# A change to a kernel

A Trainium2 kernel in Tile. Each change is traced through the code before it is run; then its result is given, and at the end why.

## The inputs

From the reference program:

~~~python
D_MODEL = 1024
BATCH = 1
SEQ = 1024
DEPTH = 1
CHUNK = 64
CONV_WIDTH = 3
CONV_DIM = D_MODEL // 2
CONV_GROUPS = 8
RET_HEADS = 4
RET_DIM = D_MODEL - CONV_DIM
RET_HEAD_DIM = RET_DIM // RET_HEADS
MIX_DIM = CONV_DIM + RET_DIM
IN_DIM = 3 * CONV_DIM + 4 * RET_DIM
D_FF = 4 * D_MODEL
ROPE_BASE = 10000.0
DECAY_OFFSET = 5.0
EPS = 1e-6
N_MOD = 6
A_HEADS = 8
A_HEAD_DIM = 64
A_WIDTH = A_HEADS * A_HEAD_DIM
IDX_HEADS = 4
IDX_DIM = 64
TOPK_MAX = 256
B_HEADS = 8
B_NOPE_DIM = 64
B_ROPE_DIM = 32
B_QK_DIM = B_NOPE_DIM + B_ROPE_DIM
B_V_DIM = 64
B_WIDTH = B_HEADS * B_V_DIM
Q_LORA = 256
KV_LORA = 128
ROPE_THETA = 10000.0
REL_BUCKETS = 32
REL_MAX_DIST = 128
N_BRANCHES = 2
D_FF_2 = 4 * D_MODEL
Q_BLOCK = 128
NEG_INF = -1e30
IN_SIZES = (A_WIDTH, A_HEAD_DIM, A_HEAD_DIM, IDX_HEADS * IDX_DIM, IDX_DIM, IDX_HEADS,
            Q_LORA, KV_LORA, B_ROPE_DIM, N_BRANCHES * D_MODEL)
D_IN = sum(IN_SIZES)
_drawn_inputs = setup_inputs
def setup_inputs(seed=0):
    out = dict(first_inputs(seed))
    for name, value in second_inputs(seed + 1).items():
        if name != "x":
            out[name + "_2"] = value
    return out
def setup_inputs(seed=0):
    import zlib
    import numpy as np
    out = dict(_drawn_inputs(seed))
    spreads = {}
    factors = {'b_ada': 2.948,
     'g_post_mix': 2.99,
     'g_pre_mlp': 3.041,
     'g_post_mlp': 3.231,
     'attn_norm_g_2': 6.442,
     'b_gate_2': 8.0,
     'q_latent_norm_g_2': 8.0,
     'kv_latent_norm_g_2': 8.0,
     'mlp_norm_g_2': 9.009,
     'final_norm_g_2': 7.423}
    for name, (base, spread) in spreads.items():
        noise = np.random.default_rng([zlib.crc32(name.encode()), seed]).standard_normal(out[name].shape)
        drawn = base * np.exp(spread * noise) if base else spread * noise
        out[name] = __import__('jax').numpy.asarray(drawn.astype(out[name].dtype))
    for name, factor in factors.items():
        out[name] = (out[name] * factor).astype(out[name].dtype)
    return out
~~~

## The kernel

This version passes the check below. Parts that the changes do not touch are left out, as marked.

~~~python
import math
from collections import deque
from contextlib import ExitStack
import numpy as np
import concourse.bass as bass
import concourse.tile as tile
from concourse import mybir
from concourse._compat import with_exitstack
F32 = mybir.dt.float32
F32R = mybir.dt.float32r
BF16 = mybir.dt.bfloat16
I32 = mybir.dt.int32
# ... lines 13 to 15 left out
P = 128
T = 512
D = 1024
EPS = 1e-6
def _short_parts(value, bits, count):
    parts, rest = [], value
    for _ in range(count - 1):
        m, e = math.frexp(rest)
        part = math.ldexp(math.floor(m * 2 ** bits), e - bits)
# ... lines 25 to 30 left out
FAST = 8 * D
GEN = QB_OFF[8]
NZ = 12
# ... lines 34 to 67 left out
    above = np.arange(P)[None, :] > np.arange(P)[:, None]
# ... lines 69 to 77 left out
        self.on = True
# ... lines 79 to 82 left out
        step = ap.ap[0][0] or 1
# ... lines 84 to 94 left out
        for _, k in out.ap[1:]:
# ... lines 96 to 153 left out
class Background:
# ... lines 155 to 157 left out
        self.held = 0
    def defer(self, fn, n=1):
        entry = [n, fn]
# ... lines 161 to 169 left out
    def add(self, gen, lane=0):
        self.lanes.setdefault(lane, deque()).append(gen)
        return gen
    def first(self, gen, lane=0):
        self.lanes.setdefault(lane, deque()).appendleft(gen)
        self.rest[lane] = 0
    def _step(self, lane):
        q = self.lanes[lane]
        while q:
            try:
                self.rest[lane] = next(q[0]) or 0
                return
            except StopIteration:
                q.popleft()
                self.rest[lane] = 0
    def tick(self, n=1):
        for _ in range(n):
# ... lines 187 to 209 left out
    def finish(self, gen=None):
        for lane, q in self.lanes.items():
            if gen is None and lane == 0 or gen is not None and gen in q:
                while q and (gen is None or gen in q):
                    self._step(lane)
class Plan:
    HOP, SAME = 0.16, 0.06
    class Step:
        __slots__ = ("engine", "dur", "rank", "fn", "needs", "takes", "frees", "end", "wait", "users", "n")
# ... lines 219 to 222 left out
    def step(self, engine, dur, rank, fn, needs=(), takes=(), frees=()):
        st = Plan.Step()
        st.engine, st.dur, st.rank, st.fn, st.takes, st.frees = engine, dur, rank, fn, takes, frees
        st.needs = [x for x in needs if x is not None]
        st.end, st.users, st.n = None, [], self.count
        st.wait = sum(x.end is None for x in st.needs)
        for x in st.needs:
            if x.end is None:
                x.users.append(st)
        self.count += 1
        self.left += 1
        if st.wait == 0:
            self.ready.append(st)
        return st
# ... lines 237 to 245 left out
    def run(self):
        while self.left:
# ... lines 248 to 266 left out
            for name in pick.frees:
                self.tokens[name].append(pick.end)
            pick.fn()
            for u in pick.users:
                u.wait -= 1
                if u.wait == 0:
                    self.ready.append(u)
class Stream:
    RAW, SPLIT = 3, 3
    class Entry:
        __slots__ = ("load", "steps", "after", "slot", "half")
    def __init__(self, m, split=3, slots=None):
        self.m, self.entries, self.split, self.slots = m, [], split, slots
        self.loads = self.splits = self.done = self.used = self.n_slots = 0
        self.parts, self.given, self.finished = {}, {}, set()
        self.rings = {}
        self.lo_engine = m.nc.vector
    def entry(self, steps, load=None, after=0, half=None):
        e = Stream.Entry()
        e.steps, e.load, e.after, e.half = steps, load, after, half
        if half != 1:
            self.n_slots += 1
        e.slot = self.n_slots - 1
        self.entries.append(e)
        return len(self.entries) - 1
    def ring(self, name, size, last):
        r = self.rings.setdefault(name, [])
        r.append(last)
        return r[-1 - size] + 1 if len(r) > size else 0
    def parts_of(self, raw, w):
        def steps(hi, lo):
            nc, engine = self.m.nc, self.lo_engine
            src = raw()
            return [lambda: nc.scalar.activation(hi[:, :w], src, AF.Copy),
                    lambda: engine.tensor_sub(lo[:, :w], src, hi[:, :w].bitcast(F32))]
        return steps
    def raw_tile(self):
        return self.m.sp.tile([P, D], F32, tag="wr", bufs=self.RAW, name="wr")
    def add(self, width, pieces):
        x = {}
        def load():
            raw = x["raw"] = self.raw_tile()
            for dst, src in pieces:
# ... lines 310 to 315 stand in the diff
        self.add(k * n, [(lambda raw: raw[:, :k * n].rearrange("p (k m) -> p k m", k=k), src)])
    def rows(self, w, r0, c0=0, n=D):
        self.add(n, [(lambda raw: raw[:, :n], w[r0:r0 + P, c0:c0 + n])])
# ... lines 319 to 331 left out
    def _split(self):
        m, i = self.m, self.splits
        hi, lo = self.slot_tiles(i)
        steps = deque(self.entries[i].steps(hi, lo))
        later = []
        def advance():
            steps.popleft()()
            if steps:
# ... lines 340 to 342 left out
            while self.done in self.finished:
                self.done += 1
            self.loads_ahead()
        def rest():
            while steps:
# ... lines 348 to 351 left out
    def loads_ahead(self, n=None):
        while self.loads < len(self.entries) and (n is None or self.loads < n):
# ... lines 354 to 370 left out
    def next(self, ahead=None):
        n = self.used + (ahead or 0)
        if not ahead:
            top = self.entries[self.used].slot + self.split
            n = self.used + 1
            while n < len(self.entries) and self.entries[n].slot < top:
                n += 1
        self.split_ahead(n)
        hi, lo, rest = self.parts.pop(self.used)
        self.used += 1
        rest()
        self.loads_ahead()
        return hi, lo
class Model:
    LEAD0 = 1.5
    PER, LATSQ = 1, 1
    def __init__(self, ctx, tc, a):
# ... lines 388 to 390 left out
        self.sp = ctx.enter_context(tc.tile_pool(name="sb", bufs=1))
        self.pp = ctx.enter_context(tc.tile_pool(name="ps", bufs=1, space=PSUM))
        self.dp = ctx.enter_context(tc.tile_pool(name="dr", bufs=1, space=bass.MemoryType.DRAM))
        ctx.enter_context(tc.manual_schedule())
        self.bg = Background(self.clock)
        self.ws = Stream(self)
# ... lines 397 to 399 left out
    def t2(self, dt=F32):
        return self.sp.tile([P, T], dt, tag="t2", bufs=8, name="t2")
    def t4(self, dt=F32):
        return self.sp.tile([P, 2 * T], dt, tag="t4", bufs=2, name="t4")
# ... lines 404 to 407 left out
    def ps(self):
        return self.pp.tile([P, T], F32, tag="ps", bufs=4, name="ps")
    def pd(self):
        return self.pp.tile([P, 2, T], F32, tag="pd", bufs=2, name="pd")
# ... lines 412 to 416 left out
    def unit(self, out, w, x, nk=8, m=P, ticks=1):
        for k in range(nk):
            if k % 2 == 1:
                self.bg.tick(ticks)
            s, r = slice(k * m, k * m + m), slice(k * T, k * T + T)
            self.mm3(out, w[0][:, s], w[1][:, s], x[0][:, r], x[1][:, r], k == 0, k == nk - 1)
# ... lines 423 to 428 left out
        for _ in range(3):
# ... lines 430 to 454 left out
    def sq_add(self, acc, src, first, engine=None):
# ... lines 456 to 462 left out
    def split(self, hi, lo, raw, n=2 * T):
# ... lines 464 to 565 left out
    def vectors(self, group, queue):
# ... lines 567 to 570 left out
        rows = self.sp.tile([P, P], F32, tag="t2", bufs=8, name="rows", padded_shape=[P, T])
# ... lines 572 to 575 left out
        cols = self.keep([P, n], name=f"cols{group}")
# ... lines 577 to 604 left out
        for i, src in enumerate((w, s, c)):
# ... lines 606 to 616 left out
        for H in range(2):
# ... lines 618 to 622 left out
        for H in range(2):
# ... lines 624 to 639 left out
        for part in _short_parts(2 * math.pi, 7, 5):
# ... lines 641 to 709 left out
    def x_turn(self, H, p, k, bs=range(4)):
# ... lines 711 to 726 left out
    def first_products(self, hA, begin_b):
        nc, ws, bg = self.nc, self.ws, self.bg
# ... lines 729 to 733 left out
        step = plan.step
# ... lines 735 to 793 left out
        for j in range(8):
# ... lines 795 to 815 left out
            for i in range(3):
                last = step("PE", 1.3 if j else 1.8, j, lambda j=j, i=i: products(j, (2 * i, 2 * i + 1)), [a, h, last])
# ... lines 818 to 834 left out
    def retention(self, q, k, v):
        nc = self.nc
        state = {}
        for H in range(2):
            ssp = self.tiny(16)
            for h in range(4):
# ... lines 841 to 845 left out
                for b in range(4):
                    n = T - b * P
                    c0 = h * D + H * T + b * P
# ... lines 849 to 865 left out
                if H == 0:
                    pk = self.ps()
                    for b in range(4):
                        c0 = h * D + b * P
# ... lines 870 to 883 left out
                qs = q[:, h * D + H * T:h * D + H * T + T]
# ... lines 885 to 893 left out
            for h in range(4):
                p = self.ps()
                self.rows_from(p, y[:, 4 * h:4 * h + 4])
                qs = q[:, h * D + H * T:h * D + H * T + T]
# ... lines 898 to 909 left out
        hi, lo = hl()
# ... lines 911 to 935 left out
        nc, ws = self.nc, self.ws
# ... lines 937 to 956 left out
        nc, ws, bg = self.nc, self.ws, self.bg
# ... lines 958 to 961 left out
            p = self.ps() if n % 6 < 4 else self.pp.tile([P, T], F32, tag="pd", bufs=2, name="pd", padded_shape=[P, 2 * T])
# ... lines 963 to 1011 left out
        def add(dst, op, d):
            nc.gpsimd.dma_start(as_pairs(dst), self.opd[:, self.OPS.index(op), 2 * d:2 * d + 2], accum_op=ALU.add)
# ... lines 1014 to 1039 left out
        nc, ws, bg, fs = self.nc, self.ws, self.bg, self.fs
# ... lines 1041 to 1098 left out
    def reload(self, H, ticks=0):
# ... lines 1100 to 1109 left out
    def pair(self):
        return self.U(F32R), self.U(F32R)
# ... lines 1112 to 1119 left out
        for H in range(2):
# ... lines 1121 to 1129 left out
        for _ in range(2):
# ... lines 1131 to 1133 left out
    def plan_mlp(self, w1, w2):
# ... lines 1135 to 1159 left out
                y["raw"] = s.raw_tile()
                nc.sync.dma_start(as_pairs(y["raw"]), block(r, c, d))
            s.entry(lambda hi, lo: steps(y["raw"])(hi, lo), load, s.ring("wr", s.RAW, len(s.entries)))
# ... lines 1163 to 1174 left out
        for d in range(8):
            def load(d=d):
                nc.sync.dma_start(as_pairs(kept("b", d)), block(1, 1, d))
            def steps(hi, lo, d=d):
                t = kept("t", d)
                return [lambda: sub(t, kept("b", d), t)] + parts(t)(hi, lo)
# ... lines 1181 to 1214 left out
        after = max(s.ring("wr", s.RAW, n + 4), s.ring("t4", 2, n + 4))
        s.entry(first, load, after, half=n % 2)
# ... lines 1217 to 1219 left out
        nc, a, ws = self.nc, self.a, self.ws
# ... lines 1221 to 1237 left out
        for _ in v0:
# ... lines 1239 to 1262 left out
        for _ in stats:
# ... lines 1264 to 1266 left out
    def block1(self):
        nc, a, bg, ws = self.nc, self.a, self.bg, self.ws
# ... lines 1269 to 1318 left out
        def values(H):
            h = (hA, hB)[H]
            pds = [self.pd(), self.pd()]
            for kk in range(4):
                w = ws.next()
# ... lines 1324 to 1345 left out
        for m in (6, 7):
            p = self.ps()
            self.unit(p, ws.next(), hA)
            put_raw(m, 0, p)
        pds = values(0)
        bg.finish(self.gB)
        v = self.U()
        put_values(0, pds)
        for m in range(8):
            p = self.ps()
            self.unit(p, ws.next(), hB)
            put_raw(m, 1, p)
        bg.flush()
        q, k = qk
        put_values(1, values(1))
        bg.finish(gR)
# ... lines 1362 to 1367 stand in the diff
        def parts(hl, src, i, H):
            for m in range(4):
                self.mix_part(hl, src, i, m, H)
                yield
        for part in range(4):
            if part == 3:
                bg.finish(ret)
                k = v = None
                mix.append(self.pair())
                bg.add(parts(mix[0], u, 0, 0))
            for m in range(4):
# ... lines 1379 to 1385 stand in the diff
                    nc.scalar.activation(um, pf, AF.Copy)
                elif part == 1:
                    nc.vector.tensor_mul(um, pf, um)
                elif part == 2:
                    cw = self.col["conv_w"]
                    t = self.t4()
# ... lines 1392 to 1397 left out
                else:
                    t = self.t4()
                    nc.scalar.activation(t, pf, AF.Silu)
# ... lines 1401 to 1406 stand in the diff
        bg.add(self.bias_table(), lane=2)
        mix.append(self.pair())
        bg.add(parts(mix[1], u, 0, 1))
        bg.add(parts(mix[1], q, 1, 1))
        xs, hs = [None, None], [None, None]
        xs[0] = self.reload(0)
        f, acc = self.out_proj(mix[0])
        bg.finish()
        def chain_a(f, acc):
            yield from self.chain_head(xs[0], f, acc, G1, None, 0)
            hs[0] = self.pair()
            yield from self.norm_mod(xs[0], self.Rw, A2, B2, *hs[0])
        def chain_b(f, acc):
            yield from self.chain_head(xs[1], f, acc, G1, nc.vector, 1)
            yield from self.norm_ops(xs[1], hs[0], self.Rw, A2, B2, ops)
        bg.finish(gD)
        gA = bg.add(chain_a(f, acc))
        xs[1] = self.reload(1)
        f, acc = self.out_proj(mix[1])
        mix = None
# ... lines 1427 to 1432 stand in the diff
        g_attn = self.col["attn_norm_g_2"]
        acc = [None, None]
# ... lines 1435 to 1448 left out
        def after_p3():
            def chain():
                yield from squares(0, 1)
                yield from self.chain_head(xs[0], self.outs[0], acc[0], G2, nc.vector)
                while not p7:
                    yield
                hs[0] = self.pair()
                yield from self.norm_mod(xs[0], self.Rw, g_attn, None, *hs[0])
# ... lines 1457 to 1460 left out
        def after_p7():
            p7.append(1)
            self.small = lambda: self.pd()[:, 0]
            xs[1] = self.reload(1, 5)
            bg.add(squares(1, 1), lane=1)
        self.down(False, {"P2": after_p2, "P3": after_p3, "P7": after_p7}, {"P7": before_p7, "P4": before_p4})
        bg.finish()
        while bg.lanes.get(1):
            bg._step(1)
        self.small = self.ps
        for j in range(4):
            c21 = self.place(1, 0, j)
            nc.vector.tensor_add(c21, self.last[j], c21)
            self.sq_add(acc[1], c21, False, nc.vector)
        self.last = None
# ... lines 1476 to 1479 left out
    def mix_part(self, hl, src, i, m, H):
        c0 = m * D + H * T
# ... lines 1482 to 1494 left out
        rb = self.sp.tile([P, P], F32, tag="t2", bufs=8, name="rb", padded_shape=[P, T])
# ... lines 1496 to 1511 left out
        src = bass.AP(tensor=tab.tensor, offset=tab.offset + 127, ap=[[1152, 8], [-1, P], [1, D]])
# ... lines 1513 to 1516 left out
        hi, lo, t = self.tiny(n), self.tiny(n), self.tiny(n)
# ... lines 1518 to 1545 left out
    def bias_general(self):
# ... lines 1547 to 1550 left out
        self.clock.on = False
        rv = nc.values_load(self.flag, min_val=0, max_val=1)
        self.flag_v = rv
        with self.tc.If(rv > 0):
# ... lines 1555 to 1568 left out
            for qbs in (range(7), range(7, 8)):
# ... lines 1570 to 1584 left out
                for h in range(8):
# ... lines 1586 to 1591 left out
                    c0 = FAST + h * GEN + o0
                    nc.gpsimd.dma_start(self.biasd[:, c0:c0 + n_all], acc[:, s])
        self.clock.on = True
    def plan2(self):
# ... lines 1596 to 1620 stand in the diff
            pieces = []
            for o, c, n, step in ((0, 0, 64, 64), (512, 64, 32, 32), (768, 80, 16, 32), (784, 64, 16, 32)):
                pieces.append((lambda raw, o=o, n=n, step=step:
                               bass.AP(tensor=raw.tensor, offset=raw.offset + o,
                                       ap=[raw.ap[0], [step, 8], [1, n]]), src[:, :, c:c + n]))
            s.add(D, pieces)
        src = a["w_ukv_2"].rearrange("p (h c) -> p h c", c=P)
        s.add(D, [(lambda raw: raw[:, 0:T].rearrange("p (h c) -> p h c", h=8), src[:, :, 0:64]),
                  (lambda raw: raw[:, T:D].rearrange("p (h c) -> p h c", h=8), src[:, :, 64:128])])
        for m in range(8):
            pieces = []
            for i, n in enumerate(("w_branch_a_2", "w_branch_b_2")):
                src = a[n][:, m * P:m * P + P].rearrange("(k p) m -> p k m", p=P)
                pieces.append((lambda raw, i=i: raw[:, i * T:i * T + T].rearrange("p (k m) -> p k m", k=4), src))
            s.add(D, pieces)
        for _ in range(2):
# ... lines 1637 to 1642 stand in the diff
        self.causal = self.keep([P, P], BF16, name="causal")
        nc.vector.tensor_scalar_mul(self.identb, self.ident, -1e30)
        t = self.t2()
# ... lines 1646 to 1652 left out
    def z_evac(self, kind, m, H, p):
        nc, bg = self.nc, self.bg
        c = slice(H * T, H * T + T)
        if kind == "iq":
            for e in range(2):
                s = slice((2 * m + e) * D + H * T, (2 * m + e) * D + H * T + T)
                src = p[64 * e:64 * e + 64]
                nc.scalar.activation(self.iqs[0:64, s], src, AF.Copy)
                nc.vector.tensor_sub(self.iqs[64:128, s], src, self.iqs[0:64, s].bitcast(F32))
        elif kind == "z2":
            zr = self.t2()
            nc.scalar.activation(zr[0:100], p[0:100], AF.Copy)
            lo = slice(D + H * T, D + H * T + T)
# ... lines 1666 to 1671 stand in the diff
            n = p.shape[-1]
            nc.scalar.activation(t[:, :n], p, AF.Sigmoid, bias=self.col["b_gate_2"][:, m:m + 1])
            dst = self.gates[:, m, c] if n == T else self.gates[:, m]
            bg.defer(lambda: nc.sync.dma_start(dst, t[:, :n]), 3)
        elif kind == "aq":
# ... lines 1677 to 1679 left out
        elif kind == "akv":
# ... lines 1681 to 1683 left out
    def key_rope(self, zr, H):
        nc = self.nc
        c = slice(H * T, H * T + T)
        kr = self.rope[64:96, 2 * D + H * T:2 * D + H * T + T]
# ... lines 1688 to 1690 left out
        nc.vector.tensor_mul(kr, zr[64:96], self.rope[64:96, c])
        t = self.t2()
        nc.vector.tensor_mul(t[64:96], p[0:32], self.rope[0:32, D + H * T:D + H * T + T])
# ... lines 1694 to 1713 left out
    def index_scores(self, qbs, per=1):
        nc = self.nc
        n_done = 0
        for qb in qbs:
            sc = self.score_tile(qb)
            n = P * (qb + 1)
            for c0 in range(0, n, T):
                w = min(T, n - c0)
                for h in range(4):
# ... lines 1723 to 1730 stand in the diff
                    if h == 0:
                        nc.vector.tensor_scalar_mul(sc[:, c0:c0 + w], r[:, :w], iw)
                    else:
                        nc.vector.scalar_tensor_tensor(sc[:, c0:c0 + w], r[:, :w], iw, sc[:, c0:c0 + w],
# ... lines 1735 to 1836 left out
        more, lo, hi, ti = lim[:, y], tmp[:, y], cnt[:, y], nxt[:, y]
# ... lines 1838 to 1842 left out
        nc.vector.tensor_scalar(more, lo, 65535.5, None, op0=ALU.is_gt)
# ... lines 1844 to 1872 left out
    def latents(self, raws, H):
        nc = self.nc
        for tiles, g, base in ((raws[0:2], self.col["q_latent_norm_g_2"], 0),
                               (raws[2:3], self.col["kv_latent_norm_g_2"], 2)):
            acc = self.acc_tile()
            for i, t in enumerate(tiles):
                self.sq_add(acc, t, i == 0, (None, nc.vector)[self.LATSQ])
            yield
            R = self.r_tile()
            yield from self.rstd_bcast(acc, P * len(tiles), R)
            for i, t in enumerate(tiles):
                s = slice((base + i) * D + H * T, (base + i) * D + H * T + T)
                nc.vector.scalar_tensor_tensor(t, t, g[:, i:i + 1], R, op0=ALU.mult, op1=ALU.mult)
                nc.scalar.activation(self.lat[0][:, s], t, AF.Copy)
                nc.vector.tensor_sub(self.lat[1][:, s], t, self.lat[0][:, s].bitcast(F32))
                yield
    def z_phase(self, xs, hs, f, acc, G2):
        nc, a, bg, ws = self.nc, self.a, self.bg, self.ws
        g_attn = self.col["attn_norm_g_2"]
        self.rope = self.U()
# ... lines 1893 to 1898 left out
        def start():
            yield from self.chain_head(xs[1], f, acc, G2, nc.vector)
            hs[1] = self.pair()
            yield from self.norm_mod(xs[1], self.Rw, g_attn, None, *hs[1])
# ... lines 1903 to 1906 left out
        for H in range(2):
            if H == 1:
                bg.finish(g0)
            for i in range(NZ):
                kind, m = (("iq", 0), ("iq", 1), ("z2", 0))[i] if i < 3 else ("g", i - 3)
                if i == 0 and H == 0:
                    self.iqs = self.U(F32R)
                if i == 2 and H == 0:
                    self.ik = self.U(F32R)
                w = ws.next()
                p = self.ps()
                self.unit(p[0:100] if kind == "z2" else p, w, hs[H], m=100 if kind == "z2" else P)
                r = self.z_evac(kind, m, H, p)
                if kind == "z2":
                    zrs[H] = r
                    bg.add(self.key_rope(r, H), lane=2)
# ... lines 1923 to 1929 left out
                    else:
# ... lines 1931 to 1933 left out
                        def topk():
                            mx = self.U()
                            self.mx = mx
                            self.mask = mx[:, 0:2112].bitcast(BF16)
# ... lines 1938 to 1961 stand in the diff
                p = self.ps()
                self.unit(p, w, hs[H])
                self.z_evac(kind, m, H, p)
        bg.flush()
        bg.finish()
        while bg.lanes[1]:
            bg._step(1)
        ws.lo_engine = nc.vector
    def g_pair(self, m, p):
        nc = self.nc
        t = self.t4()
# ... lines 1973 to 1979 left out
    def attention(self):
        buffers = {"pd": 2, "ps": 4, "t2": 8, "t4": 2}
# ... lines 1982 to 1985 left out
        cols = 36 * P
        def clock(c):
            n = min(int(c // cols), 15)
            return starts[n] + (c / cols - n) * per[n]
        self.qk_steps = {}
        self.inputs = {n: [] for n in range(16)}
# ... lines 1992 to 1994 left out
        self.y_last = self.last_a = self.last_b = None
        for n in range(16):
# ... lines 1997 to 2000 left out
            for p in self.PAIRS:
                c0 = c
                marks = []
                for qb in (2 * p, 2 * p + 1):
                    marks.append(self.front(clock(c), n, p, qb, marks))
                    c += P * (qb + 1)
                t0, t1 = (clock(x + 15 * P) + self.LAG for x in (c0, c))
                self.back(t0, n, p, (t1 - t0) / (p + 1), marks)
        ws = self.ws
        ws.lo_engine = self.nc.gpsimd
        self.branch_weights(starts[15])
        self.plan.run()
        ws.lo_engine = self.nc.vector
    def branch_weights(self, t):
        ws, step = self.ws, self.plan.step
# ... lines 2016 to 2022 left out
    def front(self, t, n, p, qb, marks):
        nc, step = self.nc, self.plan.step
# ... lines 2025 to 2029 left out
        def scores():
            x["lp"] = self.pd().rearrange("p a b -> p (a b)")[:, 0:w]
            (self.qk_mla if n < 8 else self.qk_dsa)(n % 8, qb, x["lp"])
        def top():
            if n < 8:
                nc.vector.reduce_max(s[:, 2:3], x["lp"], axis=mybir.AxisListType.X, negate=True)
            else:
                nc.vector.tensor_tensor_reduce(self.p_block(qb), x["lp"], self.bias_next(n - 8, qb)[:, 0:w], -1.0,
                                               3.0e38, op0=ALU.add, op1=ALU.min, accum_out=s[:, 2:3])
        def exp():
            dst = self.p_block(qb)
            if n < 8:
                nc.scalar.activation(dst, x["lp"], AF.Exp, bias=s[:, 2:3], accum_out=s[:, 0:1])
            else:
# ... lines 2044 to 2050 stand in the diff
        c = step("ACT", 0.83e-3 * w + 0.28, t + 1.0, exp, [b] + (needs if mla else []),
                 takes=take if mla else (), frees=("pd",) if mla else ())
        self.last_a, self.last_b = a, b
        self.qk_steps.setdefault(n, []).append(a)
        return {"exp": c, "s": s}
    def back(self, t, n, p, dt, marks):
        nc, step = self.nc, self.plan.step
# ... lines 2058 to 2064 left out
        def begin():
# ... lines 2066 to 2069 left out
            if e == 0 and p == self.PAIRS[0]:
                self.ys = self.t4()
# ... lines 2072 to 2113 left out
        last = None
        for k in range(p + 1):
# ... lines 2116 to 2121 left out
            last = step("PE", 0.44, t + k * dt + 1.2, lambda k=k: products(k), [c, last] + self.values[n],
# ... lines 2123 to 2130 left out
    def y_done(self, t, n, x):
        nc, step = self.nc, self.plan.step
        needs = self.y_steps[n // 2]
        if n < 8:
            self.yd_steps = getattr(self, "yd_steps", [])
            self.yd_steps.append(self.transfer(4.0, t, lambda: nc.gpsimd.dma_start(self.yd[:, n // 2], x["ys"]), needs,
                                               frees=("t4",)))
# ... lines 2138 to 2144 left out
        if n < 15:
            step("Pool", 2.4, t, lambda: low(nc.gpsimd), [a], frees=("t4",))
        else:
            step("DVE", 1.2, t, lambda: low(nc.vector), [a], frees=("t4",))
# ... lines 2149 to 2154 left out
    def qk_mla(self, h, qb, lp):
# ... lines 2156 to 2158 left out
        qs = slice(qb * P, qb * P + P)
        for c0 in range(0, n, T):
            w = min(T, n - c0)
            ks = slice(c0, c0 + w)
            diag = c0 + w == n
            self.mm3(lp[:, ks], qh[0:96, qs], ql[0:96, qs], kh[0:96, ks], kl[0:96, ks], True, not diag)
            if diag:
                nc.tensor.matmul(lp[:, n - P:n], self.identb, self.causal, start=False, stop=True)
# ... lines 2167 to 2169 left out
    def qk_dsa(self, h, qb, lp):
        nc = self.nc
        q = self.aqs[:, (h % 4) * D:(h % 4) * D + D]
        n = P * (qb + 1)
        qs = slice(qb * P, qb * P + P)
# ... lines 2175 to 2181 stand in the diff
                                 start=False, stop=True)
            elif c0 + w == n:
                nc.tensor.matmul(lp[:, n - P:n], self.identb, self.causal, start=False, stop=True)
    def v_dsa(self):
        v = self.ak[:, 2 * D:3 * D].rearrange("p (b c) -> p b c", b=8)
        return lambda j: v[:, j]
    def mla_begin(self):
        nc, ws = self.nc, self.ws
        self.yd = self.dp.tile([P, 4, D], F32, name="yd")
        self.qr = {}
        self.qk = [self.U(F32R) for _ in range(3)]
        self.vu = self.U(F32R)
        self.pb = self.U()
        self.wq = [ws.next(ahead=1), ws.next(ahead=1)]
        self.wkv = ws.next(ahead=1)
        kr = self.rope[64:96, 2 * D:3 * D]
        self.kr_steps = []
        for i in range(3):
            kh, kl = self.slot(i)[2:4]
            a = self.plan.step("ACT", 0.95, -20 + i, lambda kh=kh: nc.scalar.activation(kh[64:96], kr, AF.Copy))
            self.kr_steps.append(self.plan.step(
# ... lines 2203 to 2205 left out
    def q_rope(self, g, H):
        nc, step = self.nc, self.plan.step
        dst = self.qr[g] = self.rope[:, 3 * D:4 * D] if g == 0 else self.rope[:, 0:D]
        c = slice(H * T, H * T + T)
        x = {}
        def product(part):
            p = x[part] = self.ps()
            for k in range(2):
                s = slice(part + g * P, part + g * P + P)
                xs = slice(k * D + H * T, k * D + H * T + T)
                self.mm3(p, self.wq[k][0][:, s], self.wq[k][1][:, s], self.lat[0][:, xs], self.lat[1][:, xs],
                         k == 0, k == 1)
        def side():
            x["t"] = self.t2()
            nc.vector.scalar_tensor_tensor(x["t"], x[768], self.SC, self.rope[:, D + H * T:D + H * T + T],
# ... lines 2221 to 2230 left out
    def mla_inputs(self, n):
        starts = self.starts
        pair, e = n // 2, n % 2
# ... lines 2234 to 2243 left out
        rope = self.rope_rows(t + 4 - 6 * (e == 0), n, done)
        self.inputs[n] = [s for q in self.q_parts for s in q[e]] + [rope] + self.kr_steps
    def latent_product(self, t, pair, which, H, done):
        nc, step = self.nc, self.plan.step
# ... lines 2248 to 2276 left out
    def transfer(self, dur, t, fn, needs, takes=(), frees=()):
# ... lines 2278 to 2280 left out
        nc, step = self.nc, self.plan.step
# ... lines 2282 to 2290 left out
            nc.gpsimd.tensor_sub(ql[64:96], x["raw"][64:96], qh[64:96].bitcast(F32))
# ... lines 2292 to 2294 left out
    def latent_values(self, t, pair, c, done):
        nc, step = self.nc, self.plan.step
# ... lines 2297 to 2316 left out
        for e in range(2):
            b = step("ACT", 0.28, t, lambda e=e: high(e), [a])
            out.append(step("DVE", 0.34, t, lambda e=e: low(e), [b], frees=("ps",) if e else ()))
        return out
    def dsa_inputs(self, h):
        nc, step, starts = self.nc, self.plan.step, self.starts
# ... lines 2323 to 2326 left out
        def load():
            x["raw"] = self.t4()
# ... lines 2329 to 2332 left out
            nc.gpsimd.tensor_sub(self.aqs[64:128, s], x["raw"][0:64], self.aqs[0:64, s].bitcast(F32))
        t = starts[8 + h] - (20 if h < 2 else 12)
        a = self.transfer(3.2, t, load, self.qk_steps.get(8 + h - 4 if h >= 4 else 7 - 2 + (h > 1), [])
                 + [self.dsa_room], takes=("t4",))
        b = step("ACT", 0.95, t + 3, high, [a])
        c = step("Pool", 2.4, t + 3, low, [b], frees=("t4",))
        self.inputs[8 + h] = [c] + self.key_steps
# ... lines 2340 to 2343 left out
    def dsa_begin(self):
        nc, step, starts = self.nc, self.plan.step, self.starts
        x = {}
        def rooms():
# ... lines 2348 to 2350 left out
            self.ak = self.U(F32R)
            self.aqs = self.U(F32R)
        def load():
            x["raw"] = self.t4()
            nc.gpsimd.dma_start(x["raw"], self.akvd)
            self.bias_issue(3)
        def high(i):
# ... lines 2358 to 2363 stand in the diff
                nc.tensor.transpose(p[:, b], x["raw"][64:128, b * P:b * P + P], self.ident[64:128, 64:128])
        def v(lo):
            return self.ak[:, 2 * D:3 * D].rearrange("p (b c) -> p b c", b=8)[:, :, 64 * lo:64 * lo + 64]
# ... lines 2367 to 2370 left out
        t = starts[6]
        used = [s for q in self.q_parts for e in q for s in e] + self.values[7] + self.inputs[7]
        self.dsa_room = step(None, 0.0, t, rooms, used)
# ... lines 2374 to 2379 stand in the diff
        g = step(None, 0.0, t + 4, lambda: None, [b[1], c, d], frees=("t4",))
        self.key_steps = [f, g]
        def pairs():
            self.ya = self.pair()
            self.yb = self.pair()
        self.room = step(None, 0.0, starts[9], pairs, self.qk_steps[7] + self.y_steps[3])
    def yb_part(self, t, m, H):
        nc, step = self.nc, self.plan.step
# ... lines 2388 to 2396 left out
        a = self.transfer(3.2, t, load, [self.room, self.yd_steps[m]], takes=("t2",))
# ... lines 2398 to 2404 left out
    def bias_issue(self, ahead):
        nc = self.nc
        while self.bias_todo and len(self.bias_ready) < ahead:
# ... lines 2408 to 2416 left out
            self.bias_ready.append(((h, qb), t))
    def branches(self):
        nc, ws = self.nc, self.ws
# ... lines 2420 to 2475 left out
    def block2(self):
        nc, bg = self.nc, self.bg
        merged = self.branches()
        self.ya = self.yb = None
        xs, hs, xt = [self.reload(0), None], [None, None], [None, None]
# ... lines 2481 to 2500 left out
        hs = xs = None
# ... lines 2502 to 2544 left out
        def second_out():
            f, x = self.outs[1], xt[1]
            for b in range(4):
                c0, c1 = (slice(b * D + c * T, b * D + c * T + T) for c in range(2))
                nc.gpsimd.tensor_add(x[:, c1], x[:, c1], f[:, c1])
                nc.vector.tensor_add(x[:, c0], x[:, c0], f[:, c0])
# ... lines 2551 to 2555 left out
        bg.finish()
        self.finish_last(xt[1], self.last, ss[1], y[1], gf[0])
# ... lines 2558 to 2578 left out
            nc.sync.dma_start(o[:, 0:T], x[:, s])
    def run(self):
        self.biasd = self.dp.tile([P, FAST + 8 * GEN], F32, name="biasd")
# ... lines 2582 to 2587 stand in the diff
        self.z_phase(*self.block1())
        self.attention()
        self.block2()
# ... lines 2591 to 2595 left out
def kernel(**inputs):
# ... lines 2597 to 2600 left out
    inputs["vectors"] = pack_vectors(inputs)
    for name in ["vectors"] + _INS:
        v = np.ascontiguousarray(inputs[name])
# ... lines 2604 to 2606 left out
        aps[name] = nc.dram_tensor(f"in_{name}", v.shape, mybir.dt.from_np(v.dtype), kind="ExternalInput").ap()
    for name, v in CONSTS.items():
        arrays[f"const_{name}"] = v
        aps[name] = nc.dram_tensor(f"const_{name}", v.shape, mybir.dt.from_np(v.dtype), kind="ExternalInput").ap()
    aps["out"] = nc.dram_tensor("out", (D, D), F32, kind="ExternalOutput").ap()
# ... lines 2612 to 2615 left out
~~~

## The check

Each version is built for the chip and then run in the instruction-level simulator with its race detector on. The run must end, and the outputs must be finite and agree with the reference within bounds. A version can fail by a data race, a semaphore race, a deadlock, NaN or inf, wrong values, a read of memory that it has not written, or a refusal by the build. The simulator fills memory that was never written with NaN and refuses most reads of bytes that still belong to an earlier tile. Tile gives a tile its slot at its first write; tiles of one tag take their slots in the order in which the code first writes them, while other ready work may be reordered; a deadlock over slots is found when the kernel is built.

## Change 1, to the kernel above

~~~diff
--- before.py
+++ after.py
@@ -310,6 +310,11 @@
                 self.m.nc.sync.dma_start(dst(raw), src)
         after = self.ring("wr", self.RAW, len(self.entries))
         self.entry(self.parts_of(lambda: x["raw"][:, :width], width), load, after)
+    def parted(self, src, n):
+        def steps(hi, lo):
+            dma = self.m.nc.gpsimd.dma_start
+            return [lambda: dma(hi[:, :n], src[:, 1]), lambda: dma(lo[:, :n], src[:, 0])]
+        self.entry(steps)
     def cols(self, w, c0, n=P):
         k = w.shape[0] // P
         src = w[:, c0:c0 + n].rearrange("(k p) m -> p k m", p=P)
@@ -1362,6 +1367,7 @@
         bg.finish()
         bg.flush()
         gD = bg.add(ada_rest(), lane=2)
+        gS = [bg.add(self.part_slabs(e), lane=3 + e) for e in range(2)]
         ret = bg.add(self.retention(q, k, v))
         u = self.U()
         mix = []
@@ -1379,7 +1385,10 @@
                 w = ws.next()
                 p = self.pd()
                 self.unit(p[:, 0], w, hA)
+                self.slabs_held = part >= 2
                 self.unit(p[:, 1], w, hB)
+                while part >= 2 and self.slabs_open:
+                    bg._step(3 + min(self.slabs_open))
                 pf = p.rearrange("p a b -> p (a b)")
                 um = u[:, m * D:m * D + D]
                 if part == 0:
@@ -1401,6 +1410,7 @@
                     qm = q[:, m * D:m * D + D]
                     nc.vector.tensor_mul(qm, qm, t)
                     self.mix_part(mix[0], q, 1, m, 0)
+                self.slabs_held = False
         bg.finish()
         hA = hB = None
         bg.add(self.vectors(1, nc.scalar), lane=2)
@@ -1427,6 +1437,8 @@
         bg.finish(gA)
         ops = self.half_ops(hs[0])
         bg.add(chain_b(f, acc))
+        for g in gS:
+            bg.finish(g)
         self.up_first(hs[0])
         bg.finish()
         self.up_rest(ops)
@@ -1596,25 +1608,31 @@
         s, a = self.ws, self.a
         w = a["w_in_2"]
         IQ, IK, IW, CQ, CKV, KR, AK, AQ, GT = 640, 896, 960, 964, 1220, 1348, 512, 0, 1380
-        def z2():
-            pieces = []
-            for o, c, n in ((0, IK, 64), (64, KR, 32), (96, IW, 4)):
-                src = w[:, c:c + n].rearrange("(k p) m -> p k m", p=P)
-                pieces.append((lambda raw, o=o, n=n:
-                               raw[:, :800].rearrange("p (k m) -> p k m", k=8)[:, :, o:o + n], src))
-            s.add(800, pieces)
+        order = [("c", IQ), ("c", IQ + P), ("z", 0)] + [("c", GT + m * P) for m in range(NZ - 1)]
+        order += [("c", c) for c in (CQ, CQ + P, CKV)] + [("c", GT + m * P) for m in range(NZ - 1, 16)]
+        order += [("c", c) for c in (AK, AQ, AQ + P, AQ + 2 * P, AQ + 3 * P)]
+        self.slabs = []
+        for kind, c in order:
+            cs = [(0, c, P)] if kind == "c" else [(0, IK, 64), (64, KR, 32), (96, IW, 4)]
+            self.slabs.append((P if kind == "c" else 100,
+                               [(o, n, w[:, c:c + n].rearrange("(k p) m -> p k m", p=P)) for o, c, n in cs]))
+        def slab(i):
+            n = 8 * self.slabs[i][0]
+            s.parted(self.slabd[:, i, :, 0:n], n)
+        g, lat, last = 3 + NZ - 3, NZ + 2, len(order) - 5
         for _ in range(2):
-            s.cols(w, IQ)
-            s.cols(w, IQ + P)
-            z2()
-            for m in range(NZ - 3):
-                s.cols(w, GT + m * P)
-        for m in range(NZ - 3, 16):
-            s.cols(w, GT + m * P)
-        for cs in ((CQ, CQ + P, CKV), (AK, AQ, AQ + P, AQ + 2 * P, AQ + 3 * P)):
-            for _ in range(2):
-                for c in cs:
-                    s.cols(w, c)
+            for i in range(g):
+                slab(i)
+        for i in range(g, g + 2):
+            slab(i)
+        for _ in range(2):
+            for i in range(lat, lat + 3):
+                slab(i)
+        for i in range(lat + 3, last):
+            slab(i)
+        for _ in range(2):
+            for i in range(last, last + 5):
+                slab(i)
         wq = a["w_uq_2"]
         for k in range(2):
             src = wq[k * P:k * P + P].rearrange("p (h c) -> p h c", c=96)
@@ -1637,6 +1655,29 @@
             for m in range(8):
                 s.cols(a["w_out_2"], m * P)
         self.plan_mlp(a["w_ff1_2"], a["w_ff2_2"])
+    def part_slabs(self, e):
+        nc = self.nc
+        halves = [(i, h) for i in range(len(self.slabs)) for h in range(2)]
+        self.slabs_held, self.slabs_open = False, set()
+        for i, h in halves[e::2]:
+            w, pieces = self.slabs[i]
+            n = 4 * w
+            while self.slabs_held:
+                yield
+            self.slabs_open.add(e)
+            t = self.t4()
+            raw, hi = t[:, 0:n], t[:, T:T + n]
+            for o, m, src in pieces:
+                nc.sync.dma_start(raw.rearrange("p (k m) -> p k m", k=4)[:, :, o:o + m], src[:, 4 * h:4 * h + 4])
+            yield 2
+            nc.scalar.activation(hi.bitcast(F32R), raw, AF.Copy)
+            yield
+            nc.vector.tensor_sub(raw.bitcast(F32R), raw, hi)
+            yield
+            nc.sync.dma_start(self.slabd[:, i, :, n * h:n * h + n],
+                              t.rearrange("p (s m) -> p s m", s=2)[:, :, 0:n])
+            self.slabs_open.discard(e)
+            yield
     def consts2(self):
         nc, a = self.nc, self.a
         self.identb = self.keep([P, P], BF16, name="identb")
@@ -1666,6 +1707,7 @@
             nc.scalar.activation(self.ik[0:64, c], zr[0:64], AF.Copy)
             nc.scalar.activation(self.ik[64:128, c], zr[0:64], AF.Copy)
             nc.vector.tensor_sub(self.ik[0:64, lo], zr[0:64], self.ik[0:64, c].bitcast(F32))
+            nc.scalar.activation(self.ik[64:128, lo], self.ik[0:64, lo].bitcast(F32), AF.Copy)
             return zr
         elif kind == "g":
             t = self.t4()
@@ -1723,8 +1765,7 @@
                     p = self.ps()
                     s = slice(h * D + qb * P, h * D + qb * P + P)
                     nc.tensor.matmul(p[:, :w], self.iqs[:, s], self.ik[:, c0:c0 + w], start=True, stop=False)
-                    nc.tensor.matmul(p[:, :w], self.iqs[0:64, s], self.ik[0:64, D + c0:D + c0 + w],
-                                     start=False, stop=True)
+                    nc.tensor.matmul(p[:, :w], self.iqs[:, s], self.ik[:, D + c0:D + c0 + w], start=False, stop=True)
                     r = self.t2()
                     nc.scalar.activation(r[:, :w], p[:, :w], AF.Relu, scale=0.125)
                     iw = self.iw[:, qb, h:h + 1]
@@ -1938,24 +1979,27 @@
                             yield from self.top_k()
                         scores = bg.lanes[0][-1]
                         bg.add(topk())
+        def latent_products():
+            bg.finish(scores)
+            self.lat = self.pair()
+            for H in range(2):
+                raws = [self.t2(), self.t2()]
+                raws.append(self.rope[:, 3 * D + H * T:3 * D + H * T + T])
+                for m in range(3):
+                    w = ws.next()
+                    p = self.ps()
+                    self.unit(p, w, hs[H])
+                    nc.scalar.activation(raws[m], p, AF.Copy)
+                bg.add(self.latents(raws, H), lane=1)
         for m in range(NZ - 3, 16):
             w = ws.next()
             p = self.pd()
             self.unit(p[:, 0], w, hs[0])
             self.unit(p[:, 1], w, hs[1])
             self.g_pair(m, p)
-        bg.finish(scores)
+            if m == NZ - 2:
+                latent_products()
         self.bias_spread()
-        self.lat = self.pair()
-        for H in range(2):
-            raws = [self.t2(), self.t2()]
-            raws.append(self.rope[:, 3 * D + H * T:3 * D + H * T + T])
-            for m in range(3):
-                w = ws.next()
-                p = self.ps()
-                self.unit(p, w, hs[H])
-                nc.scalar.activation(raws[m], p, AF.Copy)
-            bg.add(self.latents(raws, H), lane=1)
         for H in range(2):
             for kind, m in (("akv", 0), ("aq", 0), ("aq", 1), ("aq", 2), ("aq", 3)):
                 w = ws.next()
@@ -2044,7 +2088,7 @@
                 nc.scalar.activation(dst, dst, AF.Exp, bias=s[:, 2:3], scale=-1.0, accum_out=s[:, 0:1])
         take = () if marks else (f"P{p}",)
         needs = [m["exp"] for m in marks]
-        a = step("PE", 1.3e-3 * w + 0.06, t, scores, self.inputs[n] + [self.last_a], takes=("pd",))
+        a = step("PE", 1.37e-3 * w + 0.06, t, scores, self.inputs[n] + [self.last_a], takes=("pd",))
         mla = n < 8
         b = step("DVE", 1.045e-3 * w + 0.07, t + 0.5, top, [a, self.last_b] + ([] if mla else needs),
                  takes=() if mla else take, frees=() if mla else ("pd",))
@@ -2175,7 +2219,7 @@
         for c0 in range(0, n, T):
             w = min(T, n - c0)
             nc.tensor.matmul(lp[:, c0:c0 + w], q[:, qs], self.ak[:, c0:c0 + w], start=True, stop=False)
-            nc.tensor.matmul(lp[:, c0:c0 + w], q[0:64, qs], self.ak[0:64, D + c0:D + c0 + w],
+            nc.tensor.matmul(lp[:, c0:c0 + w], q[:, qs], self.ak[:, D + c0:D + c0 + w],
                              start=False, stop=qb < 2 and c0 + w < n)
             if qb >= 2:
                 nc.tensor.matmul(lp[:, c0:c0 + w], self.identb, self.mask_tile(qb)[:, c0:c0 + w],
@@ -2358,6 +2402,8 @@
             nc.scalar.activation(self.ak[64 * i:64 * i + 64, 0:D], x["raw"][0:64], AF.Copy)
         def low():
             nc.gpsimd.tensor_sub(self.ak[0:64, D:2 * D], x["raw"][0:64], self.ak[0:64, 0:D].bitcast(F32))
+        def low_again():
+            nc.scalar.activation(self.ak[64:128, D:2 * D], self.ak[0:64, D:2 * D].bitcast(F32), AF.Copy)
         def turn():
             p = x["p"] = self.ps().rearrange("p (b c) -> p b c", b=8)
             for b in range(8):
@@ -2374,6 +2420,7 @@
         a = self.transfer(4.0, t, load, [self.dsa_room], takes=("t4",))
         b = [step("ACT", 0.95, t + 3, lambda i=i: high(i), [a]) for i in range(2)]
         c = step("Pool", 2.4, t + 3, low, [b[0]])
+        c = step("ACT", 0.95, t + 5, low_again, [c])
         d = step("PE", 0.6, t + 4, turn, [a], takes=("ps",))
         e = step("ACT", 0.49, t + 4, v_high, [d])
         f = step("DVE", 0.61, t + 4, v_low, [e], frees=("ps",))
@@ -2582,6 +2629,7 @@
         self.p1d = self.dp.tile([P, 8, T], F32, name="p1d")
         self.opd = self.dp.tile([P, 4, 16, T], F32, name="opd")
         self.xtokd = self.dp.tile([P, 2, 4 * D], F32, name="xtokd")
+        self.slabd = self.dp.tile([P, 27, 2, D], F32, name="slabd")
         self.plan1()
         self.plan2()
         self.start()
~~~

### Trace

1. Hunks in order.
- `parted`: a stream entry with no load. Its two steps are Pool DMAs, `src[:, 1]` into `hi` and `src[:, 0]` into `lo`.
- `block1`: two generators on lanes 3 and 4, a `slabs_held`/`slabs_open` protocol around parts 2 and 3, and `bg.finish(g)` before `up_first`.
- `plan2`: a 27-entry `slabs` list replaces `cols`/`z2`.
- `part_slabs`: t4 tiles, SP loads and stores, ACT and DVE work.
- `z_evac`: writes `ik[64:128, lo]`; `index_scores` reads all 128 rows.
- `z_phase`: latent products move to after m = 10.
- `front`: a planning duration only.
- `qk_dsa`/`dsa_begin`: 128-row second product, new step `low_again`.
- `run`: DRAM tile `slabd` [128, 27, 2, 1024].

2. Does the list match 27? It holds 3 (iq, iq, z), then NZ-1 = 11 gates (indices 3 to 13), 3 latents (14 to 16), 16-11 = 5 gates (17 to 21) and 5 others (22 to 26), 27 in all. `g` = 12, `lat` = 14, `last` = 22. These equal the list's boundaries.

3. Does planned order equal consumption order?
- Each H pass takes i = 0..11, so slabs 0 to 11 are read twice; i = 3 is gate 0 at slab 3 and i = 11 is gate 8 at slab 11.
- The joint gate loop starts at m = 9: slab 12, then m = 10: slab 13. At `m == NZ - 2` (10) `latent_products` takes 14, 15, 16 twice.
- Then m = 11..15 take 17 to 21, and the last loop takes 22 to 26 twice, AK first, matching `("akv", 0), ("aq", 0)...`.
The plan emits exactly this sequence.

4. Are the bytes of a slab right? With w = 128, n = 512: raw is t[:, 0:512] and hi is t[:, 512:1024]. ACT writes hi; DVE overwrites raw with raw minus hi. The store views t as (s m) with s = 2, so plane 0 is lo and plane 1 is hi; `parted` reads 1 into hi and 0 into lo. Half h goes to columns 512h to 512h+511, k-groups 4h to 4h+3, so the row is k-major, as `unit` slices it. With w = 100, n = 400, hi is at 512:912 and the store takes 0:400 of each plane. The pieces 0–64, 64–96, 96–100 fill each group. The reader takes 0:800. Nothing unwritten is read inside a finished slab.

5. Is each slab written before its read is traced? `halves[0::2]` is every h = 0 and `halves[1::2]` every h = 1, so both generators must end. `for g in gS: bg.finish(g)` ends them before `up_first`. The first slab entry follows the whole first MLP in the stream, and splitting runs three slots ahead, so it cannot be split before that point. The tile framework tracks RAW on tiles, so the Pool read waits for the SP store's completion.

6. Are the DMAs legal? The load and store stay F32 on SP. The read into a stream tile, used as float32r, is a cast if the tile carries that dtype; the Trainium skill's DMA page puts casting DMAs on GpSimd only, and the code uses `nc.gpsimd.dma_start`. The values were already written through float32r views, so a further rounding changes nothing.

7. Can t4 (two slots) lock? Both generators may hold one each. A foreground t4 first written then would wait on a release traced later, on the same ACT or DVE queue.
- Part 2, m = 0: first unit ticks freely, then `slabs_held = True`; a generator at its `while self.slabs_held` cannot open another. After the second unit, `while part >= 2 and self.slabs_open` steps each open lane until its store and `discard`. Only then is `t = self.t4()` written. Part 3, m = 3 is the same.
- `slabs_held = False` comes after the foreground's last use of t.
Closed for both visible foreground users.

8. Does the shared initialisation break that? Each generator runs `self.slabs_held, self.slabs_open = False, set()` at its first step. Lane 4's first step may erase e = 0 from the set. That affects only the first tile, opened in part 0; parts 0 and 1 give 2 × 4 × 2 units of 4 ticks = 64 ticks before the set is consulted. `discard` of an absent member is harmless. The exact pacing of `tick` is left out, but the loss appears to expire before part 2.

9. Does `bg.finish(gS[0])` lock while lane 4 holds a tile? Lane 3 then opens and closes tiles one at a time. Slots come from a free pool, so the slot it has just released serves the next tile, whatever lane 4 holds.

10. Other t4 users while the lanes are open: `retention`, `out_proj`, `chain_head`, `norm_mod` and `mix_part` bodies are left out. The MLP plan's entries with `s.ring("t4", 2, n + 4)` also use t4; whether their loads can run ahead of `up_first` into `out_proj(mix[1])` depends on which entries come first, which is not shown. This would be a place for a slot deadlock, but no printed line puts a t4 write there.

11. Loads: removing `cols` drops 'wr' ring entries, so the three `w_uq_2`/`w_ukv_2` loads may issue early, once their `after` is met in the first MLP. Their raw tiles hold the three wr slots longer. The fourth waits through `ring`. Entries without a load are provided for by `load=None`; the skipping line is left out.

12. Index keys: `iqs` has hi in rows 0–63 and lo in 64–127. `ik[:, c]` has hi in both halves. The second product now gives qhi·klo + qlo·klo, adding the missing tiny term. Rows 64–127 at D + H*T are written by the new ACT copy right after the DVE subtraction, in the same branch, for H = 0 and 1. The copy reads through an F32 bitcast and writes float32r; single input, legal partitions. No score matmul that reads its columns precedes it in the code.

13. DSA keys: `low_again` fills `ak[64:128, D:2*D]`, needing `low`. The name `c` is rebound, and `g` takes `[b[1], c, d]`, so `key_steps` includes it and every `qk_dsa` comes later. `aqs[64:128]` holds lo from `dsa_inputs`. V lies at 2D:3D, untouched. The start and stop flags of the group do not move.

14. The moved latents: `bg.finish(scores)` still precedes `self.lat = self.pair()`, and top-k sits behind scores in lane 0 as before. Four t2 raws are held by lane 1, whose generators advance during later gate units; `g_pair` uses t4 and pd, not t2. `rope[:, 3*D:]` is read only later by `q_rope`. `hs` stays alive to the last loop.

15. Weighing: ordering, contents and counts all close on printed lines. The riskiest new access is the t4 tile held across yields, closed at parts 2 and 3 by the `while part >= 2 and self.slabs_open` loop; what remains is a slot deadlock through omitted t4 users. The forecast is that the version should pass, with deadlock the next likeliest outcome.

Verdict before the run: it passes the check (chance of passing: 75 in 100).

### Result

The version passed the check.

## Why change 1 passed

A near version deadlocked:

~~~text
DeadlockException: Deadlock detected!
Tile t4_3680 (needed by I-3681, InstTensorScalarPtr from kernel.py::146) is waiting for a slot of tag 't4' (without tag= or offset=, a tile's tag is its name) of pool 'sb' (bufs=2); all of that tag's slots are held by t4_3667, t4_3669.
Tile wr_3693 (needed by I-3694, InstDMACopy from kernel.py::146) is waiting for a slot of tag 'wr' (without tag= or offset=, a tile's tag is its name) of pool 'sb' (bufs=3); all of that tag's slots are held by wr_3352, wr_3460, wr_3579.
If the tiles on a line above must be live at the same time, raise bufs= for their tag or give some of them another tag.
  line 2651, in kernel: with tile.TileContext(nc) as tc:
~~~

From that version to this one:

~~~diff
--- before.py
+++ after.py
@@ -1386,5 +1386,8 @@
                 p = self.pd()
                 self.unit(p[:, 0], w, hA)
+                self.slabs_held = part >= 2
                 self.unit(p[:, 1], w, hB)
+                while part >= 2 and self.slabs_open:
+                    bg._step(3 + min(self.slabs_open))
                 pf = p.rearrange("p a b -> p (a b)")
                 um = u[:, m * D:m * D + D]
@@ -1408,4 +1411,5 @@
                     nc.vector.tensor_mul(qm, qm, t)
                     self.mix_part(mix[0], q, 1, m, 0)
+                self.slabs_held = False
         bg.finish()
         hA = hB = None
@@ -1655,7 +1659,11 @@
         nc = self.nc
         halves = [(i, h) for i in range(len(self.slabs)) for h in range(2)]
+        self.slabs_held, self.slabs_open = False, set()
         for i, h in halves[e::2]:
             w, pieces = self.slabs[i]
             n = 4 * w
+            while self.slabs_held:
+                yield
+            self.slabs_open.add(e)
             t = self.t4()
             raw, hi = t[:, 0:n], t[:, T:T + n]
@@ -1669,4 +1677,5 @@
             nc.sync.dma_start(self.slabd[:, i, :, n * h:n * h + n],
                               t.rearrange("p (s m) -> p s m", s=2)[:, :, 0:n])
+            self.slabs_open.discard(e)
             yield
     def consts2(self):
~~~

Tag `t4` has two slots, and each slab generator keeps one across yields from its load to its store. The foreground takes the same tag in part 2 and part 3 with `t = self.t4()`. With both slots taken, that tile's first write waits for a release by instructions that the code writes later. One of them is `nc.vector.tensor_sub(raw.bitcast(F32R), raw, hi)`, and `tc.manual_schedule()` makes each engine issue its instructions in the order in which the code writes them, so a VectorE first write blocks its own release.

This version sets `self.slabs_held = part >= 2` before the second unit, so no new slab opens. It then steps open ones through their stores with `while part >= 2 and self.slabs_open`, and lets lanes open again only after the foreground's last use.

The near version lacks exactly these lines. Its message has an `InstTensorScalarPtr` needing t4_3680 while t4_3667 and t4_3669 hold both slots. The holders are likely the two slab tiles and the waiter likely part 2's convolution, whose first write is left out. The `wr` line is likely a consequence.

The deciding rule, two `bufs` shared by holders and waiter, comes from the code and the message. The build finds the deadlock, so that version gives no program; the chip is not run.

The trace in hindsight. Step 7 decided it: it found the two-slot wait, its VectorE queue cause and the hold-and-drain lines that close it. A side claim is false. Step 14 says "`rope[:, 3*D:]` is read only later by `q_rope`"; `latents` reads and rewrites it as `raws[2]`, and `q_rope` with g = 0 takes it as `dst`. Two wordings are loose, without effect on the verdict: in step 2 `g` = 12 is where the first run of twice-read slabs ends, inside the gates 3 to 13, and in step 5 the three slots of `self.split` include the current one.

The counts recompute: 27 slabs, 64 ticks, four t2 raws. Step 5 leaned on the unseen `plan1`, step 8 on the unseen body of `tick`, step 11 on unseen load-skipping lines, and step 14 on the rest of `g_pair`. Step 10's doubt about omitted t4 users and step 11's about early `wr` loads are settled for this build: no deadlock arose.

To carry over. When background generators hold tiles of a tag across yields, compare the number they can hold with `bufs`, and find the line that drains them before each foreground first write of that tag.
